# A change to a kernel

A Trainium2 kernel in Tile for eight cores. Each change is traced through the code before it is run; then its result is given, and at the end why.

## The inputs

From the reference program:

~~~python
D_MODEL = 1024
BATCH = 1
SEQ = 1024
DEPTH = 2
GRID_W = 64
CTX_LEN = 256
HEAD_DIM = 64
NA_HEADS = 6
NA_DIM = NA_HEADS * HEAD_DIM
NA_ROWS = 8
NA_COLS = 16
NA_QBLOCK = 16
NA_KSPAN = 32
HG_HEADS = 6
HG_DK = 64
HG_DV = 64
HG_DIM = HG_HEADS * HG_DV
HG_CHUNK = 64
CONV_DIM = 256
CONV_WIDTH = 3
MIX_DIM = NA_DIM + HG_DIM + CONV_DIM
N_EXPERTS = 16
EXPERT_DIM = 512
EC_CAPACITY_FACTOR = 2
ROPE_BASE = 10000.0
NORM_EPS = 1e-6
N_MOD = 6
kernel_name = 'hybrid_na_hgrn2_shortconv_ecmoe_dit'
_drawn_inputs = setup_float32
def setup_float32(seed: int = 0) -> dict:
    key = jax.random.key(0)
    ks = jax.random.split(key, 20)
    nrm = jax.random.normal
    d = D_MODEL
    in_cols = sum(_in_sizes())
    return {
        'x': nrm(ks[0], (BATCH, SEQ, d), jnp.float32),
        'c': nrm(ks[1], (BATCH, d), jnp.float32),
        'ctx': nrm(ks[2], (BATCH, CTX_LEN, d), jnp.float32),
        'c_ctx': nrm(ks[3], (d,), jnp.float32),
        'w_mod': nrm(ks[4], (DEPTH, d, N_MOD * d), jnp.float32) * (0.5 * d ** -0.5),
        'b_mod': 0.02 * nrm(ks[5], (DEPTH, N_MOD * d), jnp.float32),
        'norm1_w': 1.0 + 0.1 * nrm(ks[6], (DEPTH, d), jnp.float32),
        'w_in': nrm(ks[7], (DEPTH, d, in_cols), jnp.float32) * d ** -0.5,
        'na_q_norm': 1.0 + 0.1 * nrm(ks[8], (DEPTH, HEAD_DIM), jnp.float32),
        'na_k_norm': 1.0 + 0.1 * nrm(ks[9], (DEPTH, HEAD_DIM), jnp.float32),
        'na_rpb': 0.5 * nrm(ks[10], (DEPTH, NA_HEADS, 2 * NA_ROWS - 1, 2 * NA_COLS - 1), jnp.float32),
        'hg_lb_logits': nrm(ks[11], (2, DEPTH, HG_HEADS * HG_DK), jnp.float32),
        'hg_norm': 1.0 + 0.1 * nrm(ks[12], (DEPTH, HG_DV), jnp.float32),
        'conv_w': nrm(ks[13], (DEPTH, CONV_WIDTH, CONV_DIM), jnp.float32) * CONV_WIDTH ** -0.5,
        'w_out': nrm(ks[14], (DEPTH, MIX_DIM, d), jnp.float32) * MIX_DIM ** -0.5,
        'norm2_w': 1.0 + 0.1 * nrm(ks[15], (DEPTH, d), jnp.float32),
        'w_router': nrm(ks[16], (DEPTH, d, N_EXPERTS), jnp.float32) * d ** -0.5,
        'w_exp_gate': nrm(ks[17], (DEPTH, N_EXPERTS, d, EXPERT_DIM), jnp.float32) * d ** -0.5,
        'w_exp_up': nrm(ks[18], (DEPTH, N_EXPERTS, d, EXPERT_DIM), jnp.float32) * d ** -0.5,
        'w_exp_down': nrm(ks[19], (DEPTH, N_EXPERTS, EXPERT_DIM, d), jnp.float32) * EXPERT_DIM ** -0.5,
    }
def setup_float32(seed=0):
    import zlib
    import numpy as np
    out = dict(_drawn_inputs(seed))
    spreads = {}
    factors = {'ctx': 2.939, 'na_q_norm': 8.0, 'na_k_norm': 8.0, 'na_rpb': 6.267, 'hg_norm': 3.305}
    for name, (base, spread) in spreads.items():
        noise = np.random.default_rng([zlib.crc32(name.encode()), seed]).standard_normal(out[name].shape)
        drawn = base * np.exp(spread * noise) if base else spread * noise
        out[name] = jnp.asarray(drawn.astype(out[name].dtype))
    for name, factor in factors.items():
        out[name] = (out[name] * factor).astype(out[name].dtype)
    return out
def setup_inputs():
    return {k: jnp.asarray(v).astype(jnp.bfloat16) for k, v in setup_float32(0).items()}
~~~

## The kernel

This version passes the check below. Parts that the changes do not touch are left out, as marked.

~~~python
import numpy as np
import ml_dtypes
import concourse.bass as bass
from concourse import mybir
BF = mybir.dt.bfloat16
F32 = mybir.dt.float32
AF = mybir.ActivationFunctionType
ALU = mybir.AluOpType
AX = mybir.AxisListType
G8 = [list(range(8))]
T, C, TC = 128, 32, 160
RB = 4
# ... lines 13 to 26 left out
def _tables():
# ... lines 28 to 38 left out
    same = (s[:, None] // 32) == (s[None, :] // 32)
# ... lines 40 to 52 left out
    for c in range(8):
# ... lines 54 to 61 left out
        sm = np.zeros((2, 6, 16), np.float32)
# ... lines 63 to 80 left out
def kernel(tc, ins, outs):
    nc = tc.nc
    V, S, Gp, PE = nc.vector, nc.scalar, nc.gpsimd, nc.tensor
# ... lines 84 to 95 left out
    with es:
# ... lines 97 to 100 left out
        def b1(shape=(128, 512), dt=F32):
            return ps.tile(list(shape), dt, name="b1", tag="b1", bufs=4)
# ... lines 103 to 144 left out
        identb, bones = cbf[:, 0:128], cbf[:, 128:256]
# ... lines 146 to 275 left out
        def late_params():
            V.tensor_tensor(lbd[:].rearrange("p (d b) -> p d b", d=2), lg[:, :, 1], lg[:, :, 0], ALU.subtract)
            sigmoid_(lb[:], lbd[:])
            V.tensor_scalar(omlb[:], lb[:], -0.5, 0.5, ALU.mult, ALU.add)
            V.tensor_tensor(lb[:], lb[:], omlb[:], ALU.add)
        for l in range(2):
# ... lines 282 to 285 left out
            def router_w():
                V.tensor_copy(wrf[:], wrb[:, l])
                for v in range(1 if last else 2):
                    V.tensor_tensor(wrs[:, v], wrb[:, l], aco[:, 1, v].unsqueeze(2).to_broadcast([128, 8, 16]), ALU.mult)
            ts_ = cp.tile([128, 2, 16], F32, name="ts", tag="ts")
            def router_b():
                nv = 1 if last else 2
                tb = cp.tile([128, 8, 16], F32, name="tb", tag="tb")
                for v in range(nv):
                    V.tensor_tensor(tb[:], wrf[:], mc[:, v, 3].unsqueeze(2).to_broadcast([128, 8, 16]), ALU.mult)
                    V.tensor_reduce(ts_[:, v], tb[:].rearrange("p k e -> p e k"), AX.X, ALU.add)
            def router_bp():
                nv = 1 if last else 2
                plb = b1()
                PE.matmul(plb[:, 0:16 * nv], lhsT=nhalf[:].to_broadcast([128, 128]), rhs=ts_[:, 0:nv].rearrange("p v e -> p (v e)"), start=True, stop=True, skip_group_check=True)
                S.activation(brow[:, 0:nv], plb[:, 0:16 * nv].rearrange("p (v e) -> p v e", v=nv), AF.Copy, scale=-2.0)
            def router_x(v, np_, xt, xnb, xT):
                for kk in range(2):
                    pt = b1()
# ... lines 305 to 339 left out
            with tc.sbuf_pool(name="ap%d" % l, bufs=1, reuse_waits="tile") as ap:
# ... lines 341 to 347 left out
                def norm_T(xn, np_, col0, n, v, outs_):
                    for kk in range(2):
                        pt = b1()
# ... lines 351 to 363 left out
                kct = ap.tile([128, 3, 256], BF, name="kct")
# ... lines 365 to 370 left out
                attn = tc.collective(replica_groups=G8, shared_outs=[laall[:].rearrange("p r d g -> p r (d g)"), kall[:], kct[:], vcd[:], vall[:], kvall[0][:].rearrange("p r d v -> p r (d v)"), kvall[1][:].rearrange("p r d v -> p r (d v)"), zrcv[:]] + ([] if last else [mo1]), sems=8 if last else 9)
                with ExitStack() as stk:
# ... lines 373 to 400 left out
                    def pfeat(ci, out):
                        w = wins[l][ci]
                        for b in range(3):
                            for k in range(8):
                                PE.matmul(out[:, b * 160:(b + 1) * 160], lhsT=w[:, k, b * 128:(b + 1) * 128], rhs=hT[:, k, :], start=(k == 0), stop=(k == 7), skip_group_check=True)
                    def ptok(ci):
                        w = wins[l][ci]
                        pl, pc_ = b1(), b1()
# ... lines 409 to 421 left out
                    rs = ap.tile([128, 2, 480], F32, name="rs", tag="X")
                    qkT = ap.tile([128, 6, 160], BF, name="qkT")
# ... lines 424 to 434 left out
                    def qk_proj(n, ci):
                        p = b1()
                        pfeat(ci, p)
                        S.activation(qkf[:, 2 * n], p[:, 0:480], AF.Copy)
                        S.activation(sq[:, 480 * n:480 * n + 480], p[:, 0:480], AF.Square)
                    def qk_rot(n):
                        prt = b1()
                        PE.matmul(prt[:, 0:480], lhsT=rw[:, n], rhs=qkf[:, 2 * n], start=True, stop=True)
                        pms[n] = b1()
# ... lines 444 to 457 left out
                    S.activation(sg[:, 0:480], pz[:, 0:480], AF.Tanh, scale=0.5)
# ... lines 459 to 461 left out
                    S.activation(sg[:, 480:960], pz[:, 512:992], AF.Tanh, scale=0.5)
# ... lines 463 to 467 left out
                    S.activation(rs[:, 1], pms[1][:, 0:480], AF.Ln, bias=eps[:])
                    S.activation(rs[:, 0], pms[0][:, 0:480], AF.Ln, bias=eps[:])
                    Gp.tensor_scalar(kk_[:], sg[:], -1.0, 1.0, ALU.mult, ALU.add)
                    V.tensor_tensor_scan(pp[:], rst[:], gl[:], 0.0, ALU.mult, ALU.add)
                    S.activation(rs[:, 1], rs[:, 1], AF.Exp, scale=-0.5)
# ... lines 473 to 476 left out
                    S.activation(kbr[:, 480:960], xi[:, 480:960], AF.Exp)
                    V.tensor_tensor(v6(xi)[:, 0:3, 0:128], tot[:, 0:3, 0:1].to_broadcast([128, 3, 128]), v6(pp)[:, 0:3, 0:128], ALU.subtract)
                    Gp.tensor_tensor(v6(xi)[:, 0:3, 128:160], tot[:, 0:3, 1:2].to_broadcast([128, 3, 32]), v6(pp)[:, 0:3, 128:160], ALU.subtract)
                    S.activation(kbr[:, 0:480], xi[:, 0:480], AF.Exp)
                    V.tensor_tensor(qkT[:, 3:6].rearrange("p b t -> p (b t)"), qkf[:, 3], rs[:, 1], ALU.mult)
# ... lines 482 to 488 left out
                    S.activation(v_l[:], pl[:, 0:384], AF.Copy)
                    S.activation(v_c[:], pc_[0:32, 0:384], AF.Copy)
                    exch_([
                        (laall[:].rearrange("p r d g -> p r (d g)"), lam[:].rearrange("p d g -> p (d g)"), "repeat", "R p f -> S p R f"),
                        (kall[:], qkT[:, 3:6, 0:128], "repeat", "R p b t -> S p b (R t)"),
                        (kct[:], qkT[:, 3:6, 128:160], "repeat", "R p b t -> S p b (R t)"),
# ... lines 495 to 497 left out
                    S.activation(rs[:, 0], rs[:, 0], AF.Exp, scale=-0.5)
                    pl, pc_ = ptok(6)
                    S.activation(i_l[:], pl[:, 0:384], AF.Copy)
                    S.activation(i_c[:], pc_[0:32, 0:384], AF.Copy)
                    ptl = b1((128, 6, 128), BF)
                    ptc = b1((32, 6, 128), BF)
                    for d_ in (3, 4, 5, 0, 1, 2):
                        PE.transpose(ptl[:, d_], kco[:, d_ * 160:d_ * 160 + 128], identb)
                    for d_ in range(6):
                        PE.transpose(ptc[0:32, d_], kco[:, d_ * 160 + 128:d_ * 160 + 160], identb)
# ... lines 508 to 510 left out
                    S.activation(kc[:], ptc[0:32], AF.Copy)
# ... lines 512 to 514 left out
                    for g_, (kx, ix) in enumerate(((kl, i_l), (kc, i_c))):
                        for d_ in range(6):
                            for hh in range(2):
                                h = (d_ % 3) * 2 + hh
                                PE.matmul(pkc[64 * hh:64 * hh + 64, 512 * g_ + d_ * 64:512 * g_ + d_ * 64 + 64], lhsT=kx[:, d_, 64 * hh:64 * hh + 64], rhs=ix[:, h * 64:h * 64 + 64], start=True, stop=True, skip_group_check=True)
                    V.tensor_copy(summ[:, 0].rearrange("p d v -> p (d v)"), pkc[:, 0:384])
                    S.activation(summ[:, 1].rearrange("p d v -> p (d v)"), pkc[:, 512:896], AF.Copy)
# ... lines 522 to 525 left out
                    V.tensor_tensor(qkT[:, 0:3].rearrange("p b t -> p (b t)"), qkf[:, 1], rs[:, 0], ALU.mult)
                    V.tensor_tensor(ee[:, 0:480], pp[:, 0:480], gl[:, 0:480], ALU.subtract)
                    S.activation(ee[:, 480:960], xi[:, 480:960], AF.Copy)
                    ph = b1()
                    pfeat(3, ph)
                    S.activation(hq[:], ph[:, 0:480], AF.Copy, scale=0.125)
                    u_s = ap.tile([128, 2, 160], BF, name="u_s")
                    bg = ap.tile([128, 2, 160], BF, name="bg")
                    cps = []
                    def conv_proj():
                        pa, pb_ = b1(), b1()
                        pfeat(8, pa)
                        pfeat(9, pb_)
                        cps.extend((pa, pb_))
# ... lines 540 to 546 left out
                    S.activation(qe[:], xq[:], AF.Exp)
# ... lines 548 to 561 left out
                    for d_, (pl_, pc2) in ((0, (8, 0)), (1, (0, 8))):
                        q3 = slice(3 * d_, 3 * d_ + 3)
                        for g_, pos in ((0, pl_), (1, pc2)):
                            for tg in range(ntg):
                                V.tensor_tensor(wl[:, tg, q3, pos:pos + 8], laall[:, :, q3, g_].rearrange("p r d -> p d r"), segm[:, tg, q3, pos:pos + 8], ALU.mult)
# ... lines 567 to 575 left out
                    S.activation(f2(we), f2(we), AF.Exp)
                    wb = ap.tile([128, 2, 6, 16], BF, name="wb")
                    V.tensor_tensor(wb[:, 0:ntg], we[:, 0:ntg], segm[:, 0:ntg], ALU.mult)
                    vct = ap.tile([128, 2, 384], BF, name="vct", tag="vct")
                    nc.scalar.dma_start(out=vct[:], in_=vcd[:].rearrange("(j p) f -> p j f", p=128))
                    k4 = kk_[:].rearrange("p (d c s) -> p d c s", d=6, c=5)
                    def khat_part(d_):
                        X = ap.tile([128, 1200], F32, name="X", tag="X")
# ... lines 584 to 586 left out
                        for b in range(4):
                            n = 8 * (b + 1) if d_ == 0 else 32 - 8 * b
                            dst = X[:, o_:o_ + 15 * n].rearrange("p (c s) -> p c s", s=n)
# ... lines 590 to 600 left out
                        return X, Y, regs
                    def khat_mul(d_, X, Y, regs):
# ... lines 603 to 608 left out
                    pno = b1()
                    sums = ap.tile([128, 6], F32, name="sums")
                    pbs, sps = {}, {}
                    def na_a(h):
                        pr, hh = h // 2, h % 2
                        rr = slice(64 * hh, 64 * hh + 64)
                        sp = b2()
                        q_ = qkT[rr, pr, 0:128]
                        PE.matmul(sp[:, 0:512], lhsT=q_, rhs=kwin[rr, pr, 0:512], start=True, stop=False, skip_group_check=True)
                        PE.matmul(sp[:, 512:640], lhsT=q_, rhs=kwin[rr, pr, 512:640], start=True, stop=False, skip_group_check=True)
                        for lh, rh in ((flip, toe[:, h::6]), (identb, nam[:].rearrange("p (j q) -> p j q", q=64))):
                            for n0, n1 in ((0, 512), (512, 640)):
                                PE.matmul(sp[:, n0:n1], lhsT=lh, rhs=rh[:, n0 // 64:n1 // 64], start=False, stop=lh is identb, skip_group_check=True)
                        PE.matmul(sp[:, 640:896], lhsT=q_, rhs=kct[rr, pr], start=True, stop=True, skip_group_check=True)
                        sps[h] = sp
                    def na_r(h):
                        sp = sps[h]
                        nm = ap.tile([128, 1], F32, name="nm", tag="nm", bufs=3)
                        V.tensor_reduce(nm[:], sp[:, 0:896], AX.X, ALU.max)
                        V.tensor_scalar(nm[:], nm[:], -0.125, None, ALU.mult)
                        pb = ap.tile([128, 896], BF, name="pb", tag="pb", bufs=2)
                        S.activation(pb[:], sp[:, 0:896], AF.Exp, scale=0.125, bias=nm[:], accum_out=sums[:, h:h + 1])
                        pbs[h] = pb
                    pts = {}
                    def na_t(h, on_v):
                        pb = pbs[h]
                        ptp = b1((128, 7, 128), BF)
                        for j in range(7):
                            PE.transpose(ptp[:, j], pb[:, j * 128:(j + 1) * 128], identb)
                        pt = ap.tile([128, 7, 128], BF, name="pt", tag="pt", bufs=2)
                        if on_v:
                            V.tensor_copy(pt[:], ptp[:])
                        else:
                            S.activation(pt[:], ptp[:], AF.Copy)
                        pts[h] = pt
                    def na_p(h):
                        pt = pts[h]
                        for j in range(7):
                            vv = vwin[:, j, h * 64:h * 64 + 64] if j < 5 else vct[:, j - 5, h * 64:h * 64 + 64]
                            PE.matmul(pno[:, h * 64:h * 64 + 64], lhsT=pt[:, j], rhs=vv, start=(j == 0), stop=(j == 6), skip_group_check=True)
                    CH = ((0, 1, 2, 3), (4, 5))
# ... lines 650 to 696 stand in the diff
                        if d2 == 1:
                            return gmask.unsqueeze(2).to_broadcast([128, 2, 2, 128])
                        return gmask[:, d2 // 2:d2 // 2 + 1].unsqueeze(2).to_broadcast([128, 2, 2, 128])
                    def gla_scores(d2):
                        pscr = b1()
                        for dd in range(2):
                            d_ = 2 * d2 + dd
                            o4 = pscr[:, dd * 256:dd * 256 + 256].rearrange("p (h c b t) -> p c h b t", h=2, c=4, b=4)
                            for b in range(4):
                                PE.matmul(o4[:, :, :, b], lhsT=khat[:, d_, b, 0:128], rhs=qbd[:, d_, 0:4, b], start=True, stop=True, skip_group_check=True)
                        V.tensor_tensor(ptb[:, 2 * d2:2 * d2 + 2], pscr[:].rearrange("p (d h t) -> p d h t", d=2, h=2), gm_(d2), ALU.mult)
                    pst = b1()
                    wks = {}
                    def wk_mul(tg, d_, gi, eng, tag="f960", bufs=4):
                        q3 = slice(3 * d_, 3 * d_ + 3)
                        plan = ((0, 8 if d_ == 0 else 0), (1, 0 if d_ == 0 else 8)) if tg == 0 else ((1, 0 if d_ == 0 else 8),)
                        g_, pos = plan[gi]
                        wk = ap.tile([128, 8, 3, 64], BF, name="wk", tag=tag, bufs=bufs)
                        eng.tensor_tensor(wk[:], kvall[g_][:, :, q3], wb[:, tg, q3, pos:pos + 8].rearrange("p d r -> p r d").unsqueeze(3).to_broadcast([128, 8, 3, 64]), ALU.mult)
                        wks[(tg, d_, gi)] = wk
                    def wk_sum(tg, d_, gi, n, out):
                        wk = wks[(tg, d_, gi)]
                        for r in range(8):
                            PE.matmul(out[:, d_ * 192:d_ * 192 + 192], lhsT=identb, rhs=wk[:, r].rearrange("p d v -> p (d v)"), start=(gi == 0 and r == 0), stop=(gi == n - 1 and r == 7), skip_group_check=True)
                    mm_ = f960("mm") if not last else None
                    mm_ = mm_ if last else mm_[0:2, 0:768]
                    def ada1(hf):
                        if last:
                            return
                        pm = b1()
                        for k in range(8):
                            PE.matmul(pm[0:2, 0:384], lhsT=csil[:, :, k], rhs=wm1[hf][:, k], start=(k == 0), stop=(k == 7), skip_group_check=True)
                        V.tensor_tensor(mm_[:, 384 * hf:384 * hf + 384], pm[0:2, 0:384], bm_[:, 384 * hf:384 * hf + 384], ALU.add)
# ... lines 730 to 739 stand in the diff
                    zs = ap.tile([128, 2, 4], BF, name="zs")
                    for i, col in enumerate((1, 128, 131, 162)):
                        V.tensor_copy(zs[:, :, i], zp[:, :, col])
                    exch_([(zrcv[:], zs[:].rearrange("p b i -> p (b i)"), "repeat", "R p f -> S p R f")])
# ... lines 744 to 746 left out
                    S.activation(y1_[1][:], y1_[0][:], AF.Exp)
# ... lines 748 to 750 left out
                    for np_, p in ((128, pl), (32, pc_)) if not last else ((128, pl),):
                        sgm = ap.tile([128, 384], F32, name="sgm", tag="sgm", bufs=2)
                        S.activation(sgm[0:np_], p[0:np_, 0:384], AF.Tanh, scale=0.5)
# ... lines 754 to 756 left out
                    for hh in range(2):
                        r = slice(64 * hh, 64 * hh + 64)
                        V.tensor_tensor(
                            qbd[r].rearrange("p d c b h t -> p (d c b) h t")[:, :, hh].rearrange("p (d q) t -> p d q t", d=2),
# ... lines 761 to 767 left out
                    S.activation(y0_[1][:], y0_[0][:], AF.Exp)
# ... lines 769 to 774 left out
                    na_t(1, False)
                    for gs, sgm, np_, p in gsil:
                        Gp.tensor_tensor(gs[0:np_], sgm[0:np_].rearrange("p (h v) -> p h v", h=6), hgw[0:np_].unsqueeze(1).to_broadcast([np_, 6, 64]), ALU.mult)
                    gsil = [g_[0] for g_ in gsil]
# ... lines 779 to 785 stand in the diff
                    kbl_ = h960("kbl")
                    kbl = kbl_[:, 0:768].rearrange("p (d t) -> p d t", d=6)
                    S.activation(kbl_[:, 0:768], xc[:].rearrange("p d c s -> p (d c s)"), AF.Exp)
                    ce = ap.tile([128, 6, 8], F32, name="ce")
                    S.activation(ce[:], ct[:], AF.Exp)
                    dch, pcl = ce[:, :, 0:4], ce[:, :, 4:8]
                    qin = ap.tile([128, 960], BF, name="qin")
                    S.activation(qin[:], xr[:], AF.Exp)
                    gla_scores(0)
                    na_t(2, False)
                    na_a(4)
                    gla_scores(1)
                    na_p(2)
                    V.tensor_tensor(kbl, kbl, v6(kk_)[:, :, 0:128], ALU.mult)
# ... lines 800 to 807 stand in the diff
                    if not last:
                        pscc = b1()
                        for d_ in range(6):
                            o4 = pscc[0:32, d_ * 64:d_ * 64 + 64].rearrange("p (h b t) -> p h b t", h=2, b=4)
                            for b in range(4):
                                PE.matmul(o4[:, :, b], lhsT=khat[:, d_, b, 128:160], rhs=qbd[:, d_, 4, b], start=True, stop=True, skip_group_check=True)
# ... lines 814 to 818 left out
                    if not last:
                        wk_mul(1, 0, 0, Gp, "X", 1)
                        wk_mul(1, 1, 0, Gp, "k6", 2)
                    for e in range(2):
                        ex.append((xp.tile([128, 8, 512], BF, name="wg%d" % e, tag="wg%d" % e), xp.tile([128, 8, 512], BF, name="wu%d" % e, tag="wu%d" % e)))
                        for w, nm in zip(ex[e], ("w_exp_gate", "w_exp_up")):
                            Gp.tensor_copy(w[0:1, 0, 0:1], zrcv[0:1, 0, 0:1])
                            nc.sync.dma_start(out=w[:], in_=ins[nm][l, e].rearrange("(p k) n -> p k n", k=8))
                    ptl = b1((128, 6, 128), BF)
                    for d_ in range(6):
                        PE.transpose(ptl[:, d_], kbl[:, d_], identb)
                    klb = ap.tile([128, 6, 128], BF, name="klb", tag="kl")
                    S.activation(klb[:], ptl[:], AF.Copy)
                    na_p(3)
                    na_a(5)
                    for d2 in range(3):
                        pkv = b1()
                        for dd in range(2):
                            d_ = 2 * d2 + dd
                            for hh in range(2):
                                PE.matmul(pkv[64 * hh:64 * hh + 64, dd * 256:dd * 256 + 256], lhsT=klb[:, d_, 64 * hh:64 * hh + 64], rhs=vbd[:, (d_ % 3) * 2 + hh].rearrange("p c v -> p (c v)"), start=True, stop=True, skip_group_check=True)
                        S.activation(kv[:, 2 * d2:2 * d2 + 2].rearrange("p d c v -> p (d c v)"), pkv[:], AF.Copy)
                    if not last:
                        pst1 = b2()
                        for d_ in range(2):
# ... lines 844 to 854 stand in the diff
                        od = (0, 1, 2, 3) if d_ == 0 else (3, 2, 1, 0)
                        Gp.tensor_copy(slb[:, q3, 0], kv[:, q3, od[0]])
                        for i in range(1, 3):
# ... lines 858 to 864 stand in the diff
                    V.tensor_copy(zed[:, 1:9], zrcv[:])
                    zsel = ap.tile([128, 3, 2, 4], BF, name="zsel")
                    V.tensor_copy(zsel[:], zed[:, bass.ds(pid, 3)].rearrange("p r (b i) -> p r b i", b=2))
                    for i, (col, sl_, e_) in enumerate(((0, 0, 1), (129, 2, 0), (130, 0, 3), (163, 2, 2))):
                        V.tensor_copy(zp[:, :, col], zsel[:, sl_, :, e_])
                    for b in range(2):
                        ya = ap.tile([128, 162], F32, name="ya", tag="ya", bufs=1)
                        V.tensor_scalar(ya[:], zp[:, b, 1:163], cw[:, 1, b:b + 1], None, ALU.mult)
                        V.scalar_tensor_tensor(ya[:], zp[:, b, 0:162], cw[:, 0, b:b + 1], ya[:], ALU.mult, ALU.add)
                        V.scalar_tensor_tensor(ya[:], zp[:, b, 2:164], cw[:, 2, b:b + 1], ya[:], ALU.mult, ALU.add)
# ... lines 875 to 884 stand in the diff
                        y1 = ap.tile([128, 6, 64], F32, name="y1", tag="sgm", bufs=2)
                        y2 = y1[0:np_]
                        yv = y2.rearrange("p (pr hh) v -> p hh pr v", hh=2)
                        for hh in range(2):
                            S.activation(yv[:, hh], p[hh][0:np_, 0:192].rearrange("p (h v) -> p h v", h=3), AF.Square)
                        ms = ap.tile([128, 6], F32, name="ms", tag="ms", bufs=2)
                        V.tensor_reduce(ms[0:np_], y2, AX.X, ALU.add)
                        rstd_(ms[0:np_], ms[0:np_], 1.0 / 64)
                        return y2, yv, ms
                    def gla_apply(np_, p, mx, gs, st_):
                        y2, yv, ms = st_
                        for hh in range(2):
                            V.tensor_tensor(yv[:, hh], p[hh][0:np_, 0:192].rearrange("p (h v) -> p h v", h=3), ms[0:np_, hh::2].unsqueeze(2).to_broadcast([np_, 3, 64]), ALU.mult)
# ... lines 898 to 901 left out
                    for h in range(6):
                        hc = slice(h * 64, h * 64 + 64)
                        pr, hh = h // 2, h % 2
                        rr = slice(64 * hh, 64 * hh + 64)
                        oc = slice(pr * 64, pr * 64 + 64)
                        for d_ in range(2):
                            PE.matmul(po[hh][:, oc], lhsT=ptb[:, 3 * d_ + pr, hh], rhs=i_l[:, hc], start=(h < 2 and d_ == 0), stop=False, skip_group_check=True)
                        for d_ in range(2):
                            pd = 3 * d_ + pr
                            od = (0, 1, 2, 3) if d_ == 0 else (3, 2, 1, 0)
                            for i in range(1, 4):
                                c = od[i]
                                PE.matmul(po[hh][32 * c:32 * c + 32, oc], lhsT=qin[rr, pd * 160 + 32 * c:pd * 160 + 32 * c + 32], rhs=slb[rr, pd, i - 1], start=False, stop=False, skip_group_check=True, tile_position=(64 * hh, 32 * c))
                    rsm = ap.tile([128, 6], F32, name="rsm")
                    V.reciprocal(rsm[:], sums[:])
                    V.tensor_tensor(mixk[:, 0:384].rearrange("p (h v) -> p h v", h=6), pno[:, 0:384].rearrange("p (h v) -> p h v", h=6), rsm[:].unsqueeze(2).to_broadcast([128, 6, 64]), ALU.mult)
                    if not last:
                        sc_c = ap.tile([128, 6, 64], BF, name="sc1", tag="vct")
                        S.activation(sc_c[:].rearrange("p d v -> p (d v)"), pst1[:, 0:384], AF.Copy)
                    sc_l = ap.tile([128, 6, 64], BF, name="sc0", tag="v_l")
                    S.activation(sc_l[:].rearrange("p d v -> p (d v)"), pst[:, 0:384], AF.Copy)
                    for h in range(6):
                        pr, hh = h // 2, h % 2
                        rr = slice(64 * hh, 64 * hh + 64)
                        for d_ in range(2):
# ... lines 927 to 933 stand in the diff
                        for h in range(6):
                            hc = slice(h * 64, h * 64 + 64)
                            pr, hh = h // 2, h % 2
                            rr = slice(64 * hh, 64 * hh + 64)
                            oc = slice(pr * 64, pr * 64 + 64)
                            for d_ in range(2):
                                PE.matmul(poc[hh][0:32, oc], lhsT=ptcc[:, (3 * d_ + pr) * 2 + hh], rhs=i_c[:, hc], start=(d_ == 0), stop=False, skip_group_check=True)
# ... lines 941 to 946 stand in the diff
                    ptm = b1((128, 6, 160), BF)
                    for b in range(6):
                        PE.transpose(ptm[:, b, 0:128], mixk[:, b * 128:(b + 1) * 128], identb)
                    S.activation(mixT[:, 0:3], ptm[:, 0:3, 0:128], AF.Copy)
                    V.tensor_copy(mixT[:, 3:6], ptm[:, 3:6, 0:128])
                    for hf, (w, n0, n1) in enumerate(wos):
                        po2 = b1()
# ... lines 954 to 958 left out
                        if hf == 0 and not last:
                            gla_apply(32, poc, mixc, gsil[1], st_c)
# ... lines 961 to 963 left out
                    if not last:
                        ptm2 = b1((128, 6, 32), BF)
                        for b in range(6):
                            PE.transpose(ptm2[:, b], mixc[:, b * 128:(b + 1) * 128], identb[0:32, 0:32])
# ... lines 968 to 973 stand in the diff
                aw0 = ap.tile([128, 8, 2], F32, name="aw0")
                souts = [xall[:], aw0[:]]
                if not last:
                    xcd = nc.dram_tensor("xcd%d" % l, [256, 1024], BF)
# ... lines 978 to 982 left out
                with ExitStack() as stk:
# ... lines 984 to 993 left out
                    if not last:
                        grc = gate_row(ap, 1, 0, "r4", 2, nc.sync)
                        pos = []
                        for w, n0, n1 in wos:
                            po2 = b1()
# ... lines 999 to 1004 left out
                    def split3(v, nj, aw):
# ... lines 1006 to 1014 left out
                        pat = b1((128, 128), BF)
                        PE.transpose(pat[0:96, 0:128], a3[:], identb)
                        at = ap.tile([96, 128], BF, name="at", tag="at", bufs=2)
                        V.tensor_copy(at[:], pat[0:96, 0:128])
                        return at
                    def rows(e, nj, at, out):
                        for j in range(nj):
                            PE.matmul(out[:, j * 128:(j + 1) * 128], lhsT=sel[:, 2 * j + e:2 * j + e + 1].to_broadcast([96, 128]), rhs=at[:], start=True, stop=True, skip_group_check=True)
                    def loff(nj, j):
                        return 64 * j * (2 * nj - 1 - j)
                    def rank_j(row, aw, rk, e, j, nj, lt, on_pool=False):
                        col = aw[:, j, e:e + 1]
                        jd = ap.tile([128, 128], BF, name="jd", tag="jd", bufs=2)
                        V.scalar_tensor_tensor(jd[:], row[:, 128 * j:128 * j + 128], col, thr, ALU.subtract, ALU.is_gt, accum_out=rk[:, 0, e, j:j + 1])
                        if j < nj - 1:
                            m_, o_ = 128 * (nj - 1 - j), loff(nj, j)
                            lj = lt[:, e, o_:o_ + m_]
                            if not on_pool:
                                V.tensor_scalar(lj, row[:, 128 * j + 128:nj * 128], col, 0.0, ALU.is_le, ALU.add, accum_out=rk[:, 1, e, j:j + 1])
                            else:
                                js = ap.tile([128, 512], BF, name="js", tag="js", bufs=2)
                                S.activation(js[:, 0:m_], lj, AF.Copy, accum_out=rk[:, 1, e, j:j + 1])
                    def rank_sum(e, nj, lt, prk):
                        for j in range(1, nj):
                            for i in range(j):
                                o_ = loff(nj, i) + (j - i - 1) * 128
                                PE.matmul(prk[:, e * nj + j:e * nj + j + 1], lhsT=lt[:, e, o_:o_ + 128], rhs=ones, start=(i == 0), stop=(i == j - 1), skip_group_check=True)
# ... lines 1042 to 1060 left out
                    for hf in (1, 0):
                        S.activation(rs16[:, 0, 512 * hf:512 * hf + 512], prw[0][:, 512 * hf:512 * hf + 512], AF.Copy)
                    pgs = {}
                    def gather_mm(e, k0):
                        pgx = b1()
                        for k in range(k0, k0 + 4):
                            for j in range(8):
                                PE.matmul(pgx[:, (k - k0) * 128:(k - k0) * 128 + 128], lhsT=xall[:, j, k::8], rhs=oh0[:, j, e], start=(j == 0), stop=(j == 7), skip_group_check=True)
                        pgs[(e, k0)] = pgx
                    def gather_ev(e, k0, on_v):
                        pgx = pgs[(e, k0)]
                        for k in range(k0, k0 + 4):
# ... lines 1073 to 1075 left out
                            else:
                                S.activation(dst, s_, AF.Identity, scale=aco[:, 1, 0, k:k + 1], bias=mc[:, 0, 3, k:k + 1])
# ... lines 1078 to 1093 left out
                    for hf in (1, 0):
                        S.activation(rs16[:, 1, 512 * hf:512 * hf + 512], prw[1][:, 512 * hf:512 * hf + 512], AF.Copy)
# ... lines 1096 to 1117 left out
                    prk0 = b1()
# ... lines 1119 to 1126 left out
                    if not last:
                        at1 = split3(1, 2, aw1)
                        prc = b1()
# ... lines 1130 to 1136 left out
                    if not last:
                        S.activation(rsc[:], prc[:], AF.Copy)
# ... lines 1139 to 1158 left out
                    def gate_vals(v, nj, oh, cap):
                        pvl = b1()
                        for e in range(2):
                            for j in range(nj):
                                PE.matmul(pvl[0:cap, 4 * e:4 * e + 3], lhsT=oh[:, j, e], rhs=aw3[v][:, 2 * j + e:96:32], start=(j == 0), stop=(j == nj - 1), skip_group_check=True)
                        V.tensor_reduce(vl[v][0:cap], pvl[0:cap, 0:8].rearrange("p (e i) -> p e i", e=2)[:, :, 0:3], AX.X, ALU.add)
                        V.tensor_scalar(vl[v][0:cap], vl[v][0:cap], 0.5, None, ALU.mult)
                    gts = {}
                    def slot_major(v, e, nj, oh, cap):
                        if e == 0:
                            gts[v] = ap.tile([128, 2, nj, 128], BF, name="gt%d" % v)
                        pg = b1((128, nj, 128), BF)
                        for j in range(nj):
                            PE.transpose(pg[0:cap, j], oh[:, j, e], identb)
                        if e:
                            V.tensor_copy(gts[v][0:cap, e], pg[0:cap])
                        else:
                            S.activation(gts[v][0:cap, e], pg[0:cap], AF.Copy)
                    if not last:
                        pgx = b1()
                        for k in range(8):
                            for j in range(2):
                                PE.matmul(pgx[:, k * 64:k * 64 + 64], lhsT=xcall[:, j, k::8], rhs=oh1[:, j].rearrange("p e c -> p (e c)"), start=(j == 0), stop=(j == 1), skip_group_check=True)
                        for k in range(8):
# ... lines 1183 to 1185 left out
                            else:
                                S.activation(dst, s_, AF.Identity, scale=aco[:, 1, 1, k:k + 1], bias=mc[:, 1, 3, k:k + 1])
# ... lines 1188 to 1190 left out
                    def ffn_up(e):
                        for f2 in range(2):
                            pgu = b2()
                            for i, w in enumerate(ex[e]):
                                for ff in range(2):
                                    f = 2 * f2 + ff
                                    for k in range(8):
                                        PE.matmul(pgu[:, i * 512 + ff * nt:i * 512 + (ff + 1) * nt], lhsT=w[:, k, f * 128:(f + 1) * 128], rhs=xg[:, k, e, 0:nt], start=(k == 0), stop=(k == 7), skip_group_check=True)
# ... lines 1199 to 1201 left out
                            S.activation(sgf[:, 0:2 * nt], gg, AF.Tanh, scale=0.5)
                            V.scalar_tensor_tensor(sgf[:, 0:2 * nt], sgf[:, 0:2 * nt], 1.0, gg, ALU.add, ALU.mult)
                            V.tensor_tensor(hid[:, e, 2 * f2:2 * f2 + 2, 0:nt], sgf[:, 0:2 * nt].rearrange("p (f c) -> p f c", f=2), uu.rearrange("p (f c) -> p f c", f=2), ALU.mult)
                    def ffn_down(e):
                        for v, cap in reversed(vs):
                            ye = ap.tile([128, 1024], BF, name="ye%d_%d" % (v, e))
                            for hf in range(2):
                                py = b1()
# ... lines 1210 to 1311 left out
~~~

## The check

Each version is built for the chip and then run in the instruction-level simulator with its race detector on. The run must end, and the outputs must be finite and agree with the reference within bounds. A version can fail by a data race, a semaphore race, a deadlock, NaN or inf, wrong values, a read of memory that it has not written, or a refusal by the build. The simulator fills memory that was never written with NaN and refuses most reads of bytes that still belong to an earlier tile. Tile gives a tile its slot at its first write; tiles of one tag take their slots in the order in which the code first writes them, while other ready work may be reordered; a deadlock over slots is found when the kernel is built.

## Change 1, to the kernel above

~~~diff
--- before.py
+++ after.py
@@ -650,47 +650,46 @@
                     mixk = ap.tile([128, 768], BF, name="mixk", tag="summ")
                     mixc = ap.tile([32, 768], BF, name="mixc", tag="kc") if not last else None
                     cpb = {}
-                    def ctx_s(g_):
+                    def ctx_s():
                         if last:
                             return
-                        hs = CH[g_]
-                        n_ = len(hs) * 32
                         sp = b1()
-                        for i, h in enumerate(hs):
+                        for h in range(6):
+                            g_, i = h // 3, h % 3
                             pr, hh = h // 2, h % 2
                             rr = slice(64 * hh, 64 * hh + 64)
-                            PE.matmul(sp[32 * i:32 * i + 32, 0:256], lhsT=qkT[rr, pr, 128:160], rhs=kct[rr, pr], start=True, stop=True, skip_group_check=True, tile_position=(64 * hh, 32 * i))
-                        nm = ap.tile([128, 1], F32, name="nmc", tag="nm", bufs=3)
-                        V.tensor_reduce(nm[0:n_], sp[0:n_, 0:256], AX.X, ALU.max)
-                        V.tensor_scalar(nm[0:n_], nm[0:n_], -0.125, None, ALU.mult)
-                        pb = ap.tile([128, 256], BF, name="pbc", tag="pbc", bufs=2)
-                        sm = ap.tile([128, 1], F32, name="smc", tag="smc", bufs=2)
-                        S.activation(pb[0:n_], sp[0:n_, 0:256], AF.Exp, scale=0.125, bias=nm[0:n_], accum_out=sm[0:n_])
-                        cpb[g_] = pb, sm
-                    def ctx_n(g_):
+                            PE.matmul(sp[32 * i:32 * i + 32, 256 * g_:256 * g_ + 256], lhsT=qkT[rr, pr, 128:160], rhs=kct[rr, pr], start=True, stop=True, skip_group_check=True, tile_position=(64 * hh, 32 * i))
+                        nm = ap.tile([96, 2], F32, name="nmc", tag="nm", bufs=3)
+                        V.tensor_reduce(nm[:], sp[0:96].rearrange("p (g k) -> p g k", g=2), AX.X, ALU.max)
+                        V.tensor_scalar(nm[:], nm[:], -0.125, None, ALU.mult)
+                        pb = ap.tile([96, 2, 256], BF, name="pbc")
+                        sm = ap.tile([96, 2], F32, name="smc")
+                        for g_ in range(2):
+                            S.activation(pb[:, g_], sp[0:96, 256 * g_:256 * g_ + 256], AF.Exp, scale=0.125, bias=nm[:, g_:g_ + 1], accum_out=sm[:, g_:g_ + 1])
+                        cpb[0] = pb, sm
+                    def ctx_n():
                         if last:
                             return
-                        pb, sm = cpb[g_]
-                        n_ = len(CH[g_]) * 32
-                        V.reciprocal(sm[0:n_], sm[0:n_])
-                        V.tensor_scalar(pb[0:n_], pb[0:n_], sm[0:n_], None, ALU.mult)
-                        ptp = b1((128, 2, 128), BF)
-                        for j in range(2):
-                            PE.transpose(ptp[:, j, 0:n_], pb[0:n_, j * 128:(j + 1) * 128], identb[0:n_, 0:n_])
-                        pt = ap.tile([128, 2, 128], BF, name="ptc_", tag="ptc_", bufs=2)
-                        V.tensor_copy(pt[:, :, 0:n_], ptp[:, :, 0:n_])
-                        cpb[g_] = pt
-                    def ctx_p(g_):
+                        pb, sm = cpb[0]
+                        V.reciprocal(sm[:], sm[:])
+                        for g_ in range(2):
+                            V.tensor_scalar(pb[:, g_], pb[:, g_], sm[:, g_:g_ + 1], None, ALU.mult)
+                        ptp = b1((128, 4, 96), BF)
+                        for j in range(4):
+                            PE.transpose(ptp[:, j], pb[:, j // 2, (j % 2) * 128:(j % 2) * 128 + 128], identb[0:96, 0:96])
+                        pt = ap.tile([128, 4, 96], BF, name="ptc_")
+                        V.tensor_copy(pt[:], ptp[:])
+                        cpb[1] = pt
+                    def ctx_p():
                         if last:
                             return
-                        hs, pt = CH[g_], cpb[g_]
-                        n_ = len(hs) * 32
+                        pt = cpb[1]
                         pco = b1()
-                        for i, h in enumerate(hs):
+                        for h in range(6):
+                            g_, i = h // 3, h % 3
                             for j in range(2):
-                                PE.matmul(pco[0:32, i * 64:i * 64 + 64], lhsT=pt[:, j, 32 * i:32 * i + 32], rhs=vct[:, j, h * 64:h * 64 + 64], start=(j == 0), stop=(j == 1), skip_group_check=True)
-                        h0 = hs[0]
-                        V.tensor_copy(mixc[:, h0 * 64:h0 * 64 + 2 * n_], pco[0:32, 0:2 * n_])
+                                PE.matmul(pco[0:32, h * 64:h * 64 + 64], lhsT=pt[:, 2 * g_ + j, 32 * i:32 * i + 32], rhs=vct[:, j, h * 64:h * 64 + 64], start=(j == 0), stop=(j == 1), skip_group_check=True)
+                        V.tensor_copy(mixc[:, 0:384], pco[0:32, 0:384])
                     kv = ap.tile([128, 6, 4, 64], BF, name="kv", tag="k6", bufs=2)
                     ptb = ap.tile([128, 6, 2, 128], BF, name="ptb", tag="ptb")
                     def gm_(d2):
@@ -730,10 +729,10 @@
                     na_a(0)
                     if last:
                         conv_proj()
+                    S.activation(u_s[:].rearrange("p b t -> p (b t)"), cps[1][:, 160:480], AF.Copy)
+                    S.activation(bg[:].rearrange("p b t -> p (b t)"), cps[0][:, 0:320], AF.Copy)
                     na_r(0)
                     na_a(1)
-                    S.activation(u_s[:].rearrange("p b t -> p (b t)"), cps[1][:, 160:480], AF.Copy)
-                    S.activation(bg[:].rearrange("p b t -> p (b t)"), cps[0][:, 0:320], AF.Copy)
                     for b, src in ((0, cps[0][:, 320:480]), (1, cps[1][:, 0:160])):
                         V.tensor_tensor(zp[:, b, 1:129], src[:, 0:128], u_s[:, b, 0:128], ALU.mult)
                         V.tensor_tensor(zp[:, b, 131:163], src[:, 128:160], u_s[:, b, 128:160], ALU.mult)
@@ -779,7 +778,7 @@
                     khat_mul(0, *y0_)
                     na_a(3)
                     na_r(3)
-                    ctx_s(0)
+                    ctx_s()
                     ada1(0)
                     na_p(1)
                     wk_mul(0, 0, 0, Gp if last else V)
@@ -800,8 +799,7 @@
                     V.tensor_tensor(qin[:].rearrange("p (d f) -> p d f", d=2), qin[:].rearrange("p (d f) -> p d f", d=2), hq[:].unsqueeze(1).to_broadcast([128, 2, 480]), ALU.mult)
                     na_r(4)
                     wk_mul(0, 0, 1, Gp if last else V)
-                    ctx_n(0)
-                    ctx_s(1)
+                    ctx_n()
                     wk_sum(0, 0, 0, 2, pst)
                     na_t(3, False)
                     gla_scores(2)
@@ -844,11 +842,10 @@
                             wk_sum(1, d_, 0, 1, pst1)
                     na_r(5)
                     wk_mul(0, 1, 0, V)
+                    ctx_p()
                     ada1(1)
                     wk_sum(0, 0, 1, 2, pst)
                     wk_mul(0, 1, 1, V)
-                    ctx_p(0)
-                    ctx_n(1)
                     slb = ap.tile([128, 6, 3, 64], BF, name="slb", tag="slb")
                     for d_ in range(2):
                         q3 = slice(3 * d_, 3 * d_ + 3)
@@ -858,7 +855,6 @@
                             Gp.tensor_tensor(slb[:, q3, i], slb[:, q3, i - 1], dch[:, q3, od[i]:od[i] + 1].to_broadcast([128, 3, 64]), ALU.mult)
                             Gp.tensor_tensor(slb[:, q3, i], slb[:, q3, i], kv[:, q3, od[i]], ALU.add)
                     na_t(4, False)
-                    ctx_p(1)
                     na_p(4)
                     wk_sum(0, 1, 0, 2, pst)
                     mixT = ap.tile([128, 8, 128], BF, name="mixT", tag="hT")
@@ -875,10 +871,6 @@
                         V.tensor_tensor(mixT[:, 6 + b, 0:128], ya[:, 0:128], bg[:, b, 0:128], ALU.mult)
                         V.tensor_tensor(mixTc[:, 6 + b], ya[:, 130:162], bg[:, b, 128:160], ALU.mult)
                     gr = gate_row(ap, 0, 0, "X", 1, nc.scalar)
-                    if l == 0:
-                        late_params()
-                    router_w()
-                    router_b()
                     na_t(5, False)
                     wk_sum(0, 1, 1, 2, pst)
                     def gla_stats(np_, p):
@@ -927,7 +919,8 @@
                             pd = 3 * d_ + pr
                             PE.matmul(po[hh][:, pr * 64:pr * 64 + 64], lhsT=qc[rr, pd].rearrange("p c s -> p (c s)"), rhs=sc_l[rr, pd], start=False, stop=(d_ == 1), skip_group_check=True)
                     st_l = gla_stats(128, po)
-                    router_bp()
+                    router_w()
+                    router_b()
                     if not last:
                         poc_ = b2()
                         poc = [poc_[:, 0:512], poc_[:, 512:1024]]
@@ -941,6 +934,7 @@
                             for d_ in range(2):
                                 pd = 3 * d_ + pr
                                 PE.matmul(poc[hh][0:32, oc], lhsT=qin[rr, pd * 160 + 128:pd * 160 + 160], rhs=sc_c[rr, pd], start=False, stop=(d_ == 1), skip_group_check=True)
+                    router_bp()
                     gla_apply(128, po, mixk, gsil[0], st_l)
                     if not last:
                         st_c = gla_stats(32, poc)
@@ -968,6 +962,8 @@
                         S.activation(mixTc[:, 0:6], ptm2[:], AF.Copy)
                     hold = router_x(0, 128, x_l, xnb0, xT)
                     router_l(0, 128, af0, xT)
+                    if l == 0:
+                        late_params()
                 tc.hold_ready_signals(G8, hold.ins)
             with tc.sbuf_pool(name="ep%d" % l, bufs=1, reuse_waits="tile") as ap:
                 xall = ap.tile([128, 8, 1024], BF, name="xall", tag="big")
~~~

### Trace

1. The hunks in order.
   - ctx_s, ctx_n and ctx_p go from two calls (4 and 2 heads) to one call over six heads. Scores go to one b1 bank at `sp[32*i:32*i+32, 256*g_:256*g_+256]`, with `g_, i = h // 3, h % 3`. Tags nm, pbc, smc and ptc_ change shape, and mixc columns 0:384 are written at once.
   - The u_s and bg copies move ahead of `na_r(0)` and `na_a(1)`.
   - `ctx_s(0)` becomes `ctx_s()`, and `ctx_n(0)`, `ctx_s(1)` become `ctx_n()`.
   - `ctx_p()` stands before `ada1(1)`, and the old ctx_p(0), ctx_n(1), ctx_p(1) go.
   - router_w and router_b move behind `st_l = gla_stats(128, po)`, router_bp behind the poc loop, and late_params behind router_l.

2. Shapes of the new scores. The bank holds 512 fp32 columns, and two groups of 256 fill it exactly. Partitions used are 32·i for i = 0..2, so 0 to 95. The reduce views `sp[0:96]` as [96, 2, 256] and writes [96, 2]. Each of the 96 × 512 elements is written by one of six matmuls, so no unwritten byte is read. Every matmul has start and stop set, so a later first_mm in the same quadrant clears bits but not data, and nothing accumulates. The values would be right if the writes land.

3. Who writes which quadrant, from which rows? The call is `lhsT=qkT[rr, pr, 128:160], rhs=kct[rr, pr]`, `tile_position=(64 * hh, 32 * i)`, with hh = h % 2.
   - h=0: rows 0, column tile 0, columns 0:256.
   - h=1: rows 64, column tile 32, columns 0:256.
   - h=2: rows 0, column tile 64, columns 0:256.
   - h=3: rows 64, column tile 0, columns 256:512.
   - h=4: rows 0, column tile 32, columns 256:512.
   - h=5: rows 64, column tile 64, columns 256:512.

   So h=0 and h=3 write the same bank and quadrant 0 from different row tiles. The pairs 1/4 and 2/5 do the same in quadrants 1 and 2.

4. Did the old code have such a pair? Call 0 put h=0..3 in column tiles 0, 32, 64, 96, one write to each quadrant. Call 1 put h=4 and h=5 in tiles 0 and 32 of a fresh b1 tile. No quadrant of a bank saw two row tiles in one call. The change creates the pair.

5. Does anything order h=0 before h=3? Both are TensorE instructions, and nothing in the code waits between them. The Trainium skill on PSUM says that two TensorE writes from different row tiles of one tiling mode into one bank and quadrant raise the collision error, and that software must synchronise them. Tile gives two TensorE instructions queue order only, which does not cover row tiles. In-order completion is no shield: the Trainium skill on TensorE describes matmuls of distinct array tiles as running concurrently, starting about 4 ns apart.

6. Could the two matmuls between them separate h=0 from h=3? Both h=1 at (64, 32) and h=2 at (0, 64) use array tiles other than (0, 0) and (64, 0). A 256-column stream takes at least 256/2.4 = 107 ns, while three issue steps of a few ns, or of the 25 ns floor, give at most 75 ns. The streams of h=0 and h=3 overlap in time. Disjoint columns do not help, since the collision is by bank and quadrant.

7. Does the rest of the kernel tolerate such pairs? The inter-chunk matmuls with `tile_position=(64 * hh, 32 * c)` go to `po[hh]`, and poc is split as `poc_[:, 0:512], poc_[:, 512:1024]`, so each 64-row tile has its own bank. The poc loop does add a product with ptcc as lhsT and one of 64 rows into one bank. The allocation of ptcc is left out; a contraction over 32 or 128 rows is not the same tiling mode as one over 64. That case therefore does not clear the new one, where all six share one 64-by-32 mode.

8. ctx_n. `V.tensor_scalar(pb[:, g_], pb[:, g_], sm[:, g_:g_ + 1], ...)` runs on 96 partitions, with sm from the two Exp accumulators. Four transposes of [96, 128] give ptp[128, 4, 96] in bf16, 768 bytes and inside a bank. Each has an even run of 96 elements starting on a 4-byte boundary. Index 2·g_+j in ctx_p matches j // 2 and j % 2 in ctx_n: head 5 has g_=1, i=2, hence slots 2 and 3, columns 64:96. The indexing holds.

9. ctx_p. Head h lands in `pco[0:32, h*64:h*64+64]`, six heads giving 384 columns, copied whole to mixc. Each column block is finished by j=1 before the next head's start, so clearing its bits loses nothing. vct's tag is taken again by sc1 much later, and mixc's tag kc belonged to a tile last used by the summary matmuls. Reads come before reuse.

10. Slots. pno and pst hold two of four b1 slots for long. In ctx_s one b1 is freed by the Exps. In ctx_n ptp is freed by the copy. In ctx_p pco is freed by the mixc copy, before ada1 asks for pm. No slot waits on a later writer. The former double buffers pbc and ptc_ become single tiles written once per layer, of nearly the same total bytes.

11. Moved copies. u_s and bg read cps, which conv_proj fills before them when last is true; for layer 0 the call is in left-out lines, but the zp multiplies after it already needed u_s. The copies now stand earlier on ScalarE, still before those multiplies and before the later reads of bg.

12. Moved router work. ts_ is written by router_b before router_bp reads it, and wrf and wrs before router_x and router_l. router_bp takes a b1 after the poc loop and releases it through the brow activation. late_params still runs within l = 0, after layer 0's own reads and before layer 1. These close by program order and the tile dependencies.

13. Weighing. Shapes, indices, slots and moved reads hold. The open fault is the merged scores bank: heads 0/3, 1/4 and 2/5 write one bank and quadrant from row tiles 0 and 64, with only queue order between them. It stands in layer 0, where ctx_s is not skipped, and on every schedule that keeps the six matmuls together. The forecast is a PSUM bank conflict between unordered TensorE writes; the remaining doubt is whether the simulator's detector flags this row-tile pair.

Verdict before the run: it fails with a data race (chance of passing: 22 in 100).

### Result

The version failed with a data race.

~~~text
concourse.bass_interp.WorkerRaceCondition: Worker process crashed during simulation: 1 (exit code 1), 2 (exit code 1), 3 (exit code 1), 4 (exit code 1), 5 (exit code 1), 6 (exit code 1), 7 (exit code 1), 8 (exit code 1)
Worker 1 raised bass_rust.PsumBankConflict: PSUM bank conflict (core 0): PE WRITE(b1_884) and the earlier PE WRITE(b1_884) both use PSUM bank 6, partitions 0-31, and nothing orders them: the earlier instruction is PE instruction #658 and engine PE is only synchronized with PE instructions through #584. PSUM collision: two Tensor Engine matmuls from different row tiles (stationary operands at SBUF partitions 0 and 64, tiling mode 64x32) write the same PSUM bank quadrant (partitions 0-31 and 0-31) without ordering. The PE array runs different row tiles of one tiling mode concurrently; on trn2 th [cut]
Prior Instruction I-885 :  PE Matmult wait:S[DVE_88]>=90 out=[dt.float32@b1_884_set:[[512, 32], [1, 256]]] in=[dt.bfloat16@kct_266_set:[[768, 64], [1, 256]], dt.bfloat16@qkT_357_set+128:[[960, 64], [1, 32]]] start_tensor_calc=True stop_tensor_calc=True tile_size=(64, 32) tile_position=(0, 0) ldweights=False  layer=timed_kernel
Current Instruction I-888 :  PE Matmult out=[dt.float32@b1_884_set+256:[[512, 32], [1, 256]]] in=[dt.bfloat16@kct_266_set+49408:[[768, 64], [1, 256]], dt.bfloat16@qkT_357_set+61728:[[960, 64], [1, 32]]] start_tensor_calc=True stop_tensor_calc=True tile_size=(64, 32) tile_position=(64, 0) ldweights=False  layer=timed_kernel
Prior Instruction Traceback:
File "kernel.py", line 781, in kernel
ctx_s()
File "kernel.py", line 661, in ctx_s
PE.matmul(sp[32 * i:32 * i + 32, 256 * g_:256 * g_ + 256], lhsT=qkT[rr, pr, 128:160], rhs=kct[rr, pr], start=True, stop=True, skip_group_check=True, tile_position=(64 * hh, 32 * i))
~~~

## Trying a fix

Steps 3 and 5 found this fault. I-885 at tile_position (0, 0) is head 0, and I-888 at (64, 0), output offset +256, is head 3; both write b1_884, bank 6, partitions 0-31, in mode 64x32. Each row tile needs its own bank.

~~~diff
--- before.py
+++ after.py
@@ -654,17 +654,17 @@
                         if last:
                             return
-                        sp = b1()
+                        sp = b2()
                         for h in range(6):
-                            g_, i = h // 3, h % 3
+                            g_, i = h % 2, h // 2
                             pr, hh = h // 2, h % 2
                             rr = slice(64 * hh, 64 * hh + 64)
-                            PE.matmul(sp[32 * i:32 * i + 32, 256 * g_:256 * g_ + 256], lhsT=qkT[rr, pr, 128:160], rhs=kct[rr, pr], start=True, stop=True, skip_group_check=True, tile_position=(64 * hh, 32 * i))
+                            PE.matmul(sp[32 * i:32 * i + 32, 512 * g_:512 * g_ + 256], lhsT=qkT[rr, pr, 128:160], rhs=kct[rr, pr], start=True, stop=True, skip_group_check=True, tile_position=(64 * hh, 32 * i))
                         nm = ap.tile([96, 2], F32, name="nmc", tag="nm", bufs=3)
-                        V.tensor_reduce(nm[:], sp[0:96].rearrange("p (g k) -> p g k", g=2), AX.X, ALU.max)
+                        V.tensor_reduce(nm[:], sp[0:96, 0:1024].rearrange("p (g k) -> p g k", g=2)[:, :, 0:256], AX.X, ALU.max)
                         V.tensor_scalar(nm[:], nm[:], -0.125, None, ALU.mult)
                         pb = ap.tile([96, 2, 256], BF, name="pbc")
                         sm = ap.tile([96, 2], F32, name="smc")
                         for g_ in range(2):
-                            S.activation(pb[:, g_], sp[0:96, 256 * g_:256 * g_ + 256], AF.Exp, scale=0.125, bias=nm[:, g_:g_ + 1], accum_out=sm[:, g_:g_ + 1])
+                            S.activation(pb[:, g_], sp[0:96, 512 * g_:512 * g_ + 256], AF.Exp, scale=0.125, bias=nm[:, g_:g_ + 1], accum_out=sm[:, g_:g_ + 1])
                         cpb[0] = pb, sm
                     def ctx_n():
@@ -687,5 +687,5 @@
                         pco = b1()
                         for h in range(6):
-                            g_, i = h // 3, h % 3
+                            g_, i = h % 2, h // 2
                             for j in range(2):
                                 PE.matmul(pco[0:32, h * 64:h * 64 + 64], lhsT=pt[:, 2 * g_ + j, 32 * i:32 * i + 32], rhs=vct[:, j, h * 64:h * 64 + 64], start=(j == 0), stop=(j == 1), skip_group_check=True)
~~~

Grouping by hh puts heads 0, 2, 4 in the first bank and heads 1, 3, 5 in the second, so each bank sees one row tile. The readers skip the unwritten columns 256:512 and 768:1024, and ctx_p follows the new order. The new risk is the two-bank slot of b2, whose allocation is left out; the preceding scores are read by na_r(3) first, so a slot should come free. A fault in the moved router work could still show. Chance of passing: 85 in 100.

The patched version passed the check.

The run confirms that the patch cures the fault on this check; it was not run on a chip. All six heads stay in one call. It gives up the single `b1` bank: the scores now share the `b2` slots with `na_a`. "Each row tile needs its own bank" is false: the old call 0 put heads 0 and 1 in different quadrants of one bank. Two `b1` tiles split by parity are another likely place.

## Why change 1 failed

The rule is on the Trainium skill's PSUM page: matmuls from different row tiles of one tiling mode may write one bank and quadrant only with an ordering between them, and TensorE queue order does not count. Before the change, each call gave every head its own column tile, hence its own quadrant. A chip is at risk too where the two streams overlap: that page reports error 1004 at four or more fp32 columns per matmul, and these write 256.

The trace in hindsight. The forecast was right. Steps 3 to 5 decided it: equal column tiles for 0/3, 1/4 and 2/5, and queue order only. False: step 6's "at most 75 ns": 25 ns is a floor under one issue step, not a ceiling, so the overlap it derives is only an estimate; the check needs only missing order. Step 7 leaned on left-out lines for `ptcc` and for the allocation of `po`, step 9 on the left-out allocation of `kc`, and step 11 on the left-out layer 0 call of `conv_proj`. Also false: step 10's "written once per layer", since `ctx_s` and `ctx_n` return at once when `last` is true. Unsupported by the printed lines: step 12's "after layer 0's own reads": the readers of `lb` and `omlb` are not printed, so the page shows only that the call stays within l = 0. The result settles step 13's doubt: the detector does flag this row-tile pair. The patched version keeps the moved copies and router hunks and passes, so together they raised no fault in that run; none was tested alone.

To carry over. When matmuls that use only part of the array are merged into one PSUM bank, list row tile and column tile for each, and check that no bank quadrant is written from two row tiles of one tiling mode without an ordering wait or an explicit drain between them.
